# A change to a kernel

A Trainium2 kernel in Tile. Each change is traced through the code before it is run; then its result is given, and at the end why.

## The inputs

From the reference program:

~~~python
D_MODEL = 1024
BATCH = 1
SEQ = 1024
DEPTH = 2
D_MIX = D_MODEL
W_CONV = D_MIX // 4
W_GLA = D_MIX // 4
W_MLA = D_MIX // 4
W_CFM = D_MIX // 4
SC_WIDTH = 3
GLA_HEADS = 4
GLA_DV = W_GLA // GLA_HEADS
GLA_DK = GLA_DV // 2
GLA_LOWRANK = 16
GLA_TAU = 16.0
GLA_CHUNK = 64
MLA_HEADS = 4
MLA_V_DIM = W_MLA // MLA_HEADS
MLA_NOPE = 64
MLA_ROPE = 32
MLA_Q_RANK = 256
MLA_KV_RANK = 128
ROPE_BASE = 10000.0
Q_BLOCK = 128
CFM_WIDTH = 31
D_FF = 2816
FFN_CONV_WIDTH = 3
DN_ALPHA = (2.0 * DEPTH) ** 0.25
DN_BETA = (8.0 * DEPTH) ** -0.25
EPS = 1e-5
SPLIT_SIZES = (
    W_CONV, W_CONV, W_CONV,
    GLA_HEADS * GLA_DK, GLA_HEADS * GLA_DK, W_GLA, W_GLA,
    GLA_LOWRANK, GLA_LOWRANK,
    MLA_Q_RANK, MLA_KV_RANK, MLA_ROPE,
    2 * W_CFM,
)
D_IN = sum(SPLIT_SIZES)
kernel_name = 'hybrid_parallel_groups_deepnorm_encoder'
_drawn_inputs = setup_inputs
def setup_inputs(seed: int = 0) -> dict:
    key = jax.random.key(seed)
    ks = jax.random.split(key, 32)
    L = DEPTH
    nrm = lambda k, shape, scale: jax.random.normal(k, shape, jnp.float32) * scale
    gain = lambda k, shape: 1.0 + 0.02 * jax.random.normal(k, shape, jnp.float32)
    offsets = jax.random.randint(ks[1], (BATCH, 1), 0, SEQ, dtype=jnp.int32)
    positions = jnp.arange(SEQ, dtype=jnp.int32)[None, :] + offsets
    return {
        'x': jax.random.normal(ks[0], (BATCH, SEQ, D_MODEL), jnp.float32),
        'positions': positions,
        'ln_in_g': gain(ks[2], (D_MODEL,)),
        'ln_in_b': nrm(ks[3], (D_MODEL,), 0.02),
        'w_in': nrm(ks[4], (L, D_MODEL, D_IN), D_MODEL ** -0.5),
        'w_sc_conv': nrm(ks[5], (L, SC_WIDTH, W_CONV), SC_WIDTH ** -0.5),
        'w_gla_a_up': nrm(ks[6], (L, 2, GLA_LOWRANK, GLA_HEADS * GLA_DK), GLA_LOWRANK ** -0.5),
        'b_gla_a': nrm(ks[7], (L, 2, GLA_HEADS * GLA_DK), 0.02),
        'g_gla_head': gain(ks[8], (L, W_GLA)),
        'g_mla_q': gain(ks[9], (L, MLA_Q_RANK)),
        'w_mla_uq': nrm(ks[10], (L, MLA_Q_RANK, MLA_HEADS * (MLA_NOPE + MLA_ROPE)), MLA_Q_RANK ** -0.5),
        'g_mla_kv': gain(ks[11], (L, MLA_KV_RANK)),
        'w_mla_ukv': nrm(ks[12], (L, MLA_KV_RANK, MLA_HEADS * (MLA_NOPE + MLA_V_DIM)), MLA_KV_RANK ** -0.5),
        'w_cfm_dw': nrm(ks[13], (L, CFM_WIDTH, W_CFM), CFM_WIDTH ** -0.5),
        'g_cfm_ln': gain(ks[14], (L, W_CFM)),
        'b_cfm_ln': nrm(ks[15], (L, W_CFM), 0.02),
        'g_branch': gain(ks[16], (L, D_MIX)),
        'w_out': nrm(ks[17], (L, D_MIX, D_MODEL), DN_BETA * D_MIX ** -0.5),
        'ln1_g': gain(ks[18], (L, D_MODEL)),
        'ln1_b': nrm(ks[19], (L, D_MODEL), 0.02),
        'w_ffn_up': nrm(ks[20], (L, D_MODEL, 2 * D_FF), D_MODEL ** -0.5),
        'w_ffn_dw': nrm(ks[21], (L, FFN_CONV_WIDTH, 2 * D_FF), FFN_CONV_WIDTH ** -0.5),
        'w_ffn_down': nrm(ks[22], (L, D_FF, D_MODEL), DN_BETA * D_FF ** -0.5),
        'ln2_g': gain(ks[23], (L, D_MODEL)),
        'ln2_b': nrm(ks[24], (L, D_MODEL), 0.02),
    }
def setup_inputs(seed=0):
    import zlib
    import numpy as np
    out = dict(_drawn_inputs(seed))
    spreads = {}
    factors = {'b_gla_a': 8.0,
     'g_gla_head': 8.0,
     'g_mla_q': 8.0,
     'g_mla_kv': 6.668,
     'g_cfm_ln': 8.0,
     'b_cfm_ln': 8.0,
     'g_branch': 5.643}
    for name, (base, spread) in spreads.items():
        noise = np.random.default_rng([zlib.crc32(name.encode()), seed]).standard_normal(out[name].shape)
        drawn = base * np.exp(spread * noise) if base else spread * noise
        out[name] = __import__('jax').numpy.asarray(drawn.astype(out[name].dtype))
    for name, factor in factors.items():
        out[name] = (out[name] * factor).astype(out[name].dtype)
    return out
~~~

## The kernel

This version passes the check below. Parts that the changes do not touch are left out, as marked.

~~~python
import math
from contextlib import ExitStack
import concourse.bass as bass
import concourse.tile as tile
from concourse import mybir
from concourse.masks import make_identity
from concourse._compat import with_exitstack
F32 = mybir.dt.float32
F32R = mybir.dt.float32r
U8 = mybir.dt.uint8
I32 = mybir.dt.int32
AF = mybir.ActivationFunctionType
# ... lines 13 to 16 left out
P = 128
S = 1024
D = 1024
DEPTH = 2
NT = S // P
NK = D // P
HALF = 512
D_FF = 2816
NFF = D_FF // P
ALPHA = (2.0 * DEPTH) ** 0.25
# ... lines 27 to 29 left out
DV = 64
CH = 32
NC = S // CH
# ... lines 33 to 35 left out
TMW = 2 * 16 + RQ + RKV + ROPE
CFM_W = 31
C_SCB, C_SCC, C_SCH, C_Q, C_K, C_V, C_G, C_TM, C_A, C_GATE = 0, 256, 512, 768, 896, 1024, 1280, 1536, 1984, 2240
# ... lines 39 to 42 left out
def two_pi_parts(n=6, bits=8):
# ... lines 44 to 47 left out
    for _ in range(n):
        m, e = math.frexp(rest)
        c = math.ldexp(math.floor(m * 2 ** bits), e - bits)
        parts.append(c)
        rest -= c
    return parts
def rr(ap, dims, off=0):
    return bass.AP(tensor=ap.tensor, offset=ap.offset + off, ap=[list(ap.ap[0])] + [list(d) for d in dims])
class Net:
    def __init__(self, ctx, tc):
        self.tc = tc
        self.nc = nc = tc.nc
        ec = ctx.enter_context
# ... lines 61 to 68 stand in the diff
        self.n = 0
        self.ident = self.cpool.tile([P, P], F32, name="ident")
        make_identity(nc, self.ident)
        self.mhalf = self.cpool.tile([P, NC], F32, name="mhalf")
        nc.vector.memset(self.mhalf, -0.5)
        self.tiny = self.cpool.tile([P, 1], F32, name="tiny")
        nc.vector.memset(self.tiny, 2.0 ** -63)
    def nm(self, s):
        self.n += 1
        return f"{s}_{self.n}"
    def a(self, name, dtype=F32, shape=(P, 2, S)):
        return self.act.tile(list(shape), dtype, tag="a", name=self.nm(name))
    def p2(self, name):
        return self.ps.tile([P, S], F32, tag="p2", bufs=2, name=self.nm(name))
    def hb(self, name):
        return self.ps.tile([P, HALF], F32, tag="hb", bufs=4, name=self.nm(name))
    def sm(self, shape, name, tag=None, bufs=None, dtype=F32):
        kw = {} if bufs is None else {"bufs": bufs}
# ... lines 87 to 96 stand in the diff
            eng.tensor_tensor(lo[:, c], src[:, c], hi[:, c], op=ALU.subtract)
    def split_g(self, src, hi, lo, g):
        nc = self.nc
        nc.scalar.activation(hi, src, AF.Copy, scale=g)
        nc.vector.scalar_tensor_tensor(out=lo, in0=src, scalar=g, in1=hi, op0=ALU.mult, op1=ALU.subtract)
    def raw(self):
        return self.wraw.tile([P, S], F32, tag="raw", name=self.nm("raw"))
    def wtile(self):
        return self.wpool.tile([P, S], F32R, tag="w", name=self.nm("w"))
    def load_rows(self, rows, eng=None, dst=None):
        nc = self.nc
        r = self.raw()
        n = P // len(rows)
        for i, ap in enumerate(rows):
            nc.sync.dma_start(r[i * n:(i + 1) * n, :], ap)
        hi, lo = dst or (self.wtile(), self.wtile())
        self.split(r, hi, lo, eng)
        return hi, lo
    def load_cols(self, w, c0, eng=None):
        nc = self.nc
        r = self.raw()
        nc.sync.dma_start(r.rearrange("p (k m) -> p k m", k=NK),
                          w[:, c0:c0 + P].rearrange("(k p) m -> p k m", p=P))
        hi, lo = self.wtile(), self.wtile()
        self.split(r, hi, lo, eng)
        return hi, lo
    def load_perm(self, w, c0):
        nc = self.nc
        raws = []
        for i in range(2):
            r = self.raw()
            nc.sync.dma_start(r.rearrange("p (k m) -> p k m", k=NK),
                              w[:, c0 + i * P:c0 + (i + 1) * P].rearrange("(k p) m -> p k m", p=P))
            raws.append(r.rearrange("p (k h two v) -> p k h two v", k=NK, h=2, two=2))
        out = []
        for pl in range(2):
            hi, lo = self.wtile(), self.wtile()
            hv, lv = (x.rearrange("p (k i h v) -> p k i h v", k=NK, i=2, h=2) for x in (hi, lo))
            for i in range(2):
# ... lines 136 to 145 stand in the diff
        t = self.sm([P, n], f"rsq{n}")
        nc.gpsimd.tensor_scalar(t, var, eps, None, op0=ALU.add)
        nc.gpsimd.tensor_tensor(out, t, self.mhalf[:, :n], op=ALU.pow)
    def rows_T(self, loads, n, name):
        nc = self.nc
        st = self.raw()
        r = 0
        for ap in loads:
            if len(ap.shape) == 3:
                nc.sync.dma_start(st[r:r + ap.shape[0], :P].rearrange("r (h v) -> r h v", h=ap.shape[1]), ap)
            else:
                nc.sync.dma_start(st[r:r + ap.shape[0], :P], ap)
            r += ap.shape[0]
        assert r == n <= P
        ps = self.hb("rowps")
        nc.tensor.transpose(ps[:, :n], st[:n, :P], self.ident[:n, :n])
        out = self.cpool.tile([P, n], F32, tag=name, name=self.nm(name))
        nc.vector.tensor_copy(out, ps[:, :n])
        return out
    def norm(self, x, g, b, eps, last=False):
        nc = self.nc
        st = self.sm([P, 2, 6], "st")
        for j in range(2):
            nc.vector.bn_stats(st[:, j, :], x[:, j * HALF:(j + 1) * HALF])
        mv = self.sm([P, 2], "mv")
        nc.vector.bn_aggr(mv, st)
        rs = self.sm([P, 2], "rs")
        nc.vector.tensor_scalar(rs[:, 1:2], mv[:, 0:1], -1.0, None, op0=ALU.mult)
        self.rsqrt(rs[:, 0:1], mv[:, 1:2], eps)
        nc.gpsimd.tensor_tensor(rs[:, 1:2], rs[:, 1:2], rs[:, 0:1], op=ALU.mult)
        c = slice(0, HALF)
        nc.vector.scalar_tensor_tensor(out=x[:, c], in0=x[:, c], scalar=mv[:, 0:1], in1=g[:, c],
                                       op0=ALU.subtract, op1=ALU.mult)
        nc.vector.scalar_tensor_tensor(out=x[:, c], in0=x[:, c], scalar=rs[:, 0:1], in1=b[:, c],
                                       op0=ALU.mult, op1=ALU.add)
        c = slice(HALF, S)
        nc.scalar.activation(x[:, c], x[:, c], AF.Identity, bias=rs[:, 1:2], scale=rs[:, 0:1])
        nc.vector.tensor_tensor(x[:, c], x[:, c], g[:, c], op=ALU.mult)
        (nc.vector if last else nc.gpsimd).tensor_tensor(x[:, c], x[:, c], b[:, c], op=ALU.add)
    def new_hT(self):
        return [[self.hTp.tile([P, NK, HALF], F32R, tag="hT", name=self.nm("hT")) for _ in range(2)]
                for _ in range(2)]
    def to_hT(self, x, t, hT):
        nc = self.nc
        c = (t % 4) * P
        for q in range(2):
            ps = self.hb("tps")
            for k in range(4):
                kk = 4 * q + k
                nc.tensor.transpose(ps[:, k * P:(k + 1) * P], x[:, kk * P:(kk + 1) * P], self.ident)
            hi, lo = (h[:, 4 * q:4 * q + 4, c:c + P] for h in hT[t // 4])
            self.split(ps.rearrange("p (k t) -> p k t", k=4), hi, lo)
    def dense(self, ps, w, hT, halves=(0, 1)):
        nc = self.nc
        whi, wlo = (x.rearrange("p (k m) -> p k m", k=NK) for x in w)
        for f in halves:
            xhi, xlo = hT[f]
            o = ps[:, f * HALF:(f + 1) * HALF]
            for k in range(NK):
                nc.tensor.matmul(o, whi[:, k, :], xhi[:, k, :], start=k == 0, stop=False)
                nc.tensor.matmul(o, whi[:, k, :], xlo[:, k, :], start=False, stop=False)
                nc.tensor.matmul(o, wlo[:, k, :], xhi[:, k, :], start=False, stop=k == NK - 1)
    def dense_g(self, ps, w, hT):
        nc = self.nc
        whi, wlo = (x.rearrange("p (k m) -> p k m", k=NK) for x in w)
        for f in range(2):
            xhi, xlo = hT[f]
            o = ps[:, f * HALF:(f + 1) * HALF]
# ... lines 214 to 224 stand in the diff
        nc.vector.scalar_tensor_tensor(out=out[:, 1:], in0=src[:, :S - 1], scalar=w[0], in1=out[:, 1:],
# ... lines 226 to 281 stand in the diff
        self.C2 = cp.tile([P, NT, ROPE], F32, name="ropeC")
        self.S2 = cp.tile([P, NT, ROPE], F32, name="ropeS")
        hr = ROPE // 2
        ti = self.a("tabi", I32, (P, S))
        tf = self.a("tabf", F32, (P, 2 * S))
        pi_ = ti[:, :NT]
        nc.sync.dma_start(pi_, positions.rearrange("o (t p) -> p (o t)", p=P))
        pf = tf[:, :NT]
        nc.vector.tensor_copy(pf, pi_)
        fr = tf[:, NT:NT + hr]
        for j in range(hr):
            nc.gpsimd.memset(fr[:, j:j + 1], INV_FREQ[j])
        x, k = (tf[:, 128 * i:128 * (i + 1)].rearrange("p (t r) -> p t r", t=NT) for i in (1, 2))
        nc.vector.tensor_tensor(x, pf.unsqueeze(2).broadcast_to([P, NT, hr]),
                                fr.unsqueeze(1).broadcast_to([P, NT, hr]), op=ALU.mult)
        magic = 1.5 * 2.0 ** 23
        nc.vector.tensor_scalar(k, x, 1.0 / (2 * math.pi), magic, op0=ALU.mult, op1=ALU.add)
        nc.vector.tensor_scalar(k, k, -magic, None, op0=ALU.add)
        for c in two_pi_parts():
            nc.vector.scalar_tensor_tensor(out=x, in0=k, scalar=-c, in1=x, op0=ALU.mult, op1=ALU.add)
# ... lines 302 to 304 left out
        nc.vector.tensor_scalar(self.S2[:, :, :hr], self.S2[:, :, hr:], -1.0, None, op0=ALU.mult)
        nc.vector.scalar_tensor_tensor(out=k, in0=x, scalar=-1.0, in1=x, op0=ALU.mult, op1=ALU.max)
        nc.vector.tensor_scalar(k, k, -1.0, math.pi / 2, op0=ALU.mult, op1=ALU.add)
        nc.scalar.activation(self.C2[:, :, :hr], k, AF.Sin)
        nc.vector.tensor_copy(self.C2[:, :, hr:], self.C2[:, :, :hr])
    def masks(self):
        nc = self.nc
        self.msk = []
        ti = self.a("mski", I32, (P, S))
        tf = self.a("mskf", F32, (P, S))
# ... lines 315 to 319 left out
        for m in (1, 2, 4, 8, 16):
            k = self.cpool.tile([P, CH], U8, name=f"mask{m}")
            lo, hi = tf[:, :CH], tf[:, CH:2 * CH]
            nc.vector.tensor_scalar(lo, row, m, None, op0=ALU.is_ge)
            nc.vector.tensor_scalar(hi, row, 2 * m, None, op0=ALU.is_lt)
            nc.vector.tensor_tensor(k, lo, hi, op=ALU.mult)
            self.msk.append(k)
# ... lines 327 to 347 left out
    def tm_weights(self, w_in, between):
        nc = self.nc
        out = []
        for c in range(4):
# ... lines 352 to 354 left out
            hl = self.a("tmw", F32R, (P, 2, 2, TMW))
# ... lines 356 to 360 left out
    def tm_tile(self, t, hT, tw, dbuf, gk):
# ... lines 362 to 364 left out
        xhi, xlo = hT[t // 4]
# ... lines 366 to 386 left out
    def finalize(self, y, g, dst, wide=False):
# ... lines 388 to 409 left out
        for q in range(S // w):
            fs = slice(q * w, (q + 1) * w)
# ... lines 412 to 423 left out
    def gates(self, A, gaT, was, biases):
        nc = self.nc
        E, Z = self.a("gE"), self.a("gZ")
        for d in range(2):
            for f in range(2):
                fs = slice(f * HALF, (f + 1) * HALF)
# ... lines 430 to 446 left out
    def gla(self, dense, gaT, wup, rows, holder, fill):
# ... lines 448 to 451 left out
        nc.scalar.activation(qs, dense(C_Q), AF.Copy, scale=DK ** -0.5)
# ... lines 453 to 455 left out
        A = self.a("glaA")
# ... lines 457 to 468 left out
        def blocks(lhs, rhs, half):
# ... lines 470 to 506 left out
        V = holder['V']
        St = [self.a("St", F32, (P, NC, DV)) for _ in range(2)]
        def dstate(d, quarter):
# ... lines 510 to 518 left out
            for i in (range(8) if d == 0 else range(7, -1, -1)):
                c = quarter * 8 + i
                src = ps[:, i * DV:(i + 1) * DV]
                if (d == 0 and c == 0) or (d == 1 and c == NC - 1):
                    nc.vector.tensor_copy(St[d][:, c], src)
                else:
                    T = (TAf, TAb)[d]
# ... lines 526 to 533 left out
        for qt in range(4):
            ps = self.hb("ops")
            for i in range(8):
                c = qt * 8 + i
                cs = slice(c * CH, (c + 1) * CH)
                ops = [(Sm, lambda q: rr(V[q, 0, cs], [[S, 2], [1, CH]]))]
# ... lines 540 to 584 left out
    def cfm_finish(self, acc, rows):
# ... lines 586 to 588 left out
        rs = self.sm([P, NT], "crs", bufs=2)
        nb = self.sm([P, NT], "cnb", bufs=2)
        for q in range(2):
# ... lines 592 to 606 left out
            for t in range(4):
                tt = q * 4 + t
                nc.scalar.activation(xn[:, tt], ps[:, t * 256:(t + 1) * 256], AF.Identity, bias=nb[:, tt:tt + 1],
                                     scale=rs[:, tt:tt + 1])
# ... lines 611 to 623 left out
    def mla_cT(self, dbuf, gk, rows):
# ... lines 625 to 632 left out
        src = gk[:, :, 1]
# ... lines 634 to 639 left out
        for k in (2, 0, 1):
            hl = self.a("cT", F32R)
            for q in range(2):
                fs = slice(q * HALF, (q + 1) * HALF)
# ... lines 644 to 650 left out
    def mla_prep(self, w, side):
# ... lines 652 to 657 left out
        hi, lo = self.wtile(), self.wtile()
# ... lines 659 to 661 left out
        for k in range(2):
            r = self.raw()
            nc.sync.dma_start(r[:, :nw], w['w_mla_uq'][k * P:(k + 1) * P, :])
            hi, lo = self.wtile(), self.wtile()
            self.split(r[:, :nw], hi[:, :nw], lo[:, :nw])
            wq.append((hi[:, :nw], lo[:, :nw]))
        kc = self.hTp.tile([P, NT, NH, QD], F32, tag="hT", name=self.nm("kc"))
        vt = self.hTp.tile([P, NT, NH, 2 * VD], F32R, tag="hT", name=self.nm("vt"))
        qc = self.hTp.tile([P, NT, NH, QD], F32, tag="hT", name=self.nm("qc"))
# ... lines 671 to 701 left out
    def mla_head(self, qc, kc, h, out):
        out += [self.a("qk", F32R) for _ in range(2)]
        for q in range(2):
            fs = slice(q * HALF, (q + 1) * HALF)
# ... lines 706 to 714 left out
    def mla_attn(self, qc, kc, vt, qk0, y):
# ... lines 716 to 719 left out
        def scores(h, t):
# ... lines 721 to 728 left out
            for f in range(2):
                fs = slice(f * HALF, (f + 1) * HALF)
# ... lines 731 to 743 left out
                    pt = self.hTp.tile([P, 2, NK, 2 * P], F32R, tag="hT", name=self.nm("pT"))
# ... lines 745 to 779 left out
    def mixer_in(self, hT, w, rows, gk, spill, dbuf):
        nc = self.nc
        w_in = w['w_in']
# ... lines 783 to 789 left out
        taps = [None]
# ... lines 791 to 800 left out
        def work():
# ... lines 802 to 809 left out
            acc = hold['acc'] = self.a("cfacc")
            taps[0] = self.cfm_conv(u, acc, rows['cfm'])
            V = self.a("V")
# ... lines 813 to 848 left out
        while step(W, 16):
            step(M)
        while step(M):
            pass
        while step(taps[0]):
            pass
        return self.finalize(ya, rows['ga'], spill[0:256]), hold['acc']
    def _dense1(self, w_in, c0, hT):
        wt = self.pre.pop(c0, None) or self.load_cols(w_in, c0, self.nc.gpsimd)
        ps = self.p2("dn")
        self.dense(ps, wt, hT)
        return ps
    def w_out_rows(self, w_out, kt, dst=None):
        if kt // 2 == 1:
            rows = [w_out[256 + hh * 64 + (kt % 2) * 32:256 + hh * 64 + (kt % 2) * 32 + 32, :] for hh in range(4)]
        else:
            rows = [w_out[kt * P:(kt + 1) * P, :]]
        return self.load_rows(rows, None if dst else self.nc.gpsimd, dst)
    def w_out_ahead(self, w_out, spill):
        nc = self.nc
        ws, ys = {}, {}
        self.wo = ws, ys
        for kt in range(4):
            ws[kt] = self.w_out_rows(w_out, kt)
            yield 0
        for kt in range(4):
            if kt % 2 == 0:
                hl = self.hTp.tile([P, 2, 2, S], F32R, tag="hT", name=self.nm("yhl"))
            src = self.raw()
            nc.sync.dma_start(src, spill[kt * P:(kt + 1) * P, :])
            ys[kt] = hl[:, kt % 2]
            self.split(src, ys[kt][:, 0], ys[kt][:, 1])
            yield 1
    def w_out(self, yc, acc, w_out, rows, h, hsp, before_last):
        nc = self.nc
        ws, ys = self.wo
        def tile(t, kts):
            c = slice(t * P, (t + 1) * P)
            for f in range(2):
                fs = slice(f * HALF, (f + 1) * HALF)
                ps = self.hb("wop")
                for i, kt in enumerate(kts):
                    y = ys[kt]
                    self.mm3(ps, (y[:, 0, c], y[:, 1, c]), (ws[kt][0][:, fs], ws[kt][1][:, fs]), i == 0,
                             i == len(kts) - 1)
                nc.vector.scalar_tensor_tensor(out=h[t][:, fs], in0=ps, scalar=1.0 / ALPHA, in1=h[t][:, fs],
                                               op0=ALU.mult, op1=ALU.add)
                next(R, None)
# ... lines 897 to 903 stand in the diff
            halves((4, 5), yc)
            yield
            for kt in (6, 7):
                wt = self.a("wo", F32R)
                ws[kt] = self.w_out_rows(w_out, kt, (wt[:, 0], wt[:, 1]))
            yd = yield from self.cfm_finish(acc, rows)
            yield from self.finalize((yd[:, 0], yd[:, 1]), rows['gd'], None, True)
            halves((6, 7), yd)
        R = rest()
        for kts in ((0, 1), (2, 3)):
            for t in range(NT):
                if kts[0] == 0 and t % 2 == 0:
                    hp = self.a("h")
                    for i in range(2):
                        h.append(hp[:, i])
                        nc.sync.dma_start(hp[:, i], hsp[(t + i) * P:(t + i + 1) * P, :])
                tile(t, kts)
            if kts[0] == 0:
                for kt in (4, 5):
# ... lines 923 to 929 stand in the diff
    def run(self, x, positions, ln_in, layers, out):
        nc = self.nc
        LAG = 2
        nxt = {}
        def start(l):
            if l == DEPTH:
                return
            w = layers[l]
            if l == 0:
# ... lines 939 to 950 stand in the diff
            hp = self.a("h")
            for i in range(2):
                h.append(hp[:, i])
                for f in range(2 if t == 0 else 1):
                    fs = slice(f * HALF, (f + 1) * HALF) if t == 0 else slice(0, S)
# ... lines 956 to 973 stand in the diff
                self.norm(h[t], *nxt['gb'], eps)
                nc.sync.dma_start(nxt['hsp'][t * P:(t + 1) * P, :], h[t])
            lagged(src, head, lambda t: self.to_hT(h[t], t, nxt['hT']),
                   lambda t: self.tm_tile(t, nxt['hT'], nxt['tw'], nxt['dbuf'], nxt['gk']))
            rows = self.layer_rows(w)
            if l == 0:
                self.rope_tables(positions)
                self.masks()
            hsp, dbuf, spill, gk, hT = (nxt[k] for k in ('hsp', 'dbuf', 'spill', 'gk', 'hT'))
            side, acc = self.mixer_in(hT, w, rows, gk, spill, dbuf)
            att = self.mla_prep(w, side)
            ahead = self.w_out_ahead(w['w_out'], spill)
            yc = self.a("yc")
            for i, _ in enumerate(self.mla_attn(*att, yc)):
                next(side, None)
                if 8 <= i < 24 and i % 4 == 0 or i >= 3 * NT + 2 and i % 2 == 0:
                    next(ahead, None)
            for _ in ahead:
# ... lines 992 to 1006 stand in the diff
                nc.sync.dma_start(out[t * P:(t + 1) * P, fs], h[t][:, fs])
_PER_LAYER = ['w_in', 'w_sc_conv', 'w_gla_a_up', 'b_gla_a', 'g_gla_head', 'g_mla_q', 'w_mla_uq', 'g_mla_kv',
              'w_mla_ukv', 'w_cfm_dw', 'g_cfm_ln', 'b_cfm_ln', 'g_branch', 'w_out', 'ln1_g', 'ln1_b',
              'w_ffn_up', 'w_ffn_dw', 'w_ffn_down', 'ln2_g', 'ln2_b']
@with_exitstack
def kernel_body(ctx: ExitStack, tc: tile.TileContext, x, positions, ln_in_g, ln_in_b, *rest):
    *params, out = rest
    net = Net(ctx, tc)
    layers = [{n: p[l] for n, p in zip(_PER_LAYER, params)} for l in range(DEPTH)]
    net.run(x.rearrange("b s d -> (b s) d"), positions, (ln_in_g, ln_in_b), layers,
            out.rearrange("b s d -> (b s) d"))
_INS = ['x', 'positions', 'ln_in_g', 'ln_in_b'] + _PER_LAYER
_OUTS = [((1, S, D), 'float32')]
def kernel(**inputs):
    import numpy as _np
    import concourse.bacc as _bacc
# ... lines 1023 to 1029 stand in the diff
        arrays[f"in_{name}_dram"] = a
        args.append(nc.dram_tensor(f"in_{name}_dram", a.shape, _mybir.dt.from_np(a.dtype), kind="ExternalInput").ap())
    for i, (shape, dtype) in enumerate(_OUTS):
        dt = _mybir.dt.from_np(_np.dtype(dtype))
        args.append(nc.dram_tensor(f"out_{i}_dram", shape, dt, kind="ExternalOutput").ap())
    with _tile.TileContext(nc) as tc:
        kernel_body(tc, *args)
    r = _run(nc, [arrays], core_ids=[0])
    got = tuple(r.results[0][f"out_{i}_dram"] for i in range(len(_OUTS)))
    return got[0]
~~~

## The check

Each version is built for the chip and then run in the instruction-level simulator with its race detector on. The run must end, and the outputs must be finite and agree with the reference within bounds. A version can fail by a data race, a semaphore race, a deadlock, NaN or inf, wrong values, a read of memory that it has not written, or a refusal by the build. The simulator fills memory that was never written with NaN and refuses most reads of bytes that still belong to an earlier tile. Tile gives a tile its slot at its first write; tiles of one tag take their slots in the order in which the code first writes them, while other ready work may be reordered; a deadlock over slots is found when the kernel is built. The race detector takes semaphore waits and drains, with what follows from them, as order. Queue order serves between TensorE's matmuls and transposes, except in the row-tile case below; on another engine it does not order a compute instruction's write after an earlier compute instruction's read, whatever the distance. It also counts as data races, when nothing orders them, two engines on one PSUM bank and 32-partition quadrant, reads included; two matmuls from different row tiles of one tiling mode into one bank and quadrant; and two Pool instructions in which different Q7 cores both read or both write the same 16 partitions, the cores being counted from each operand's start partition. A wait on an engine's compute instruction covers its earlier compute instructions. Most reads of SBUF or PSUM bytes last written under another tensor's name are refused, padding included.

## Change 1, to the kernel above

~~~diff
--- before.py
+++ after.py
@@ -61,8 +61,9 @@
         self.cpool = ec(tc.tile_pool(name="const", bufs=1))
         self.small = ec(tc.tile_pool(name="small", bufs=4))
         self.wraw = ec(tc.tile_pool(name="wraw", bufs=3))
+        self.sums = ec(tc.tile_pool(name="sums", bufs=4))
         self.wpool = ec(tc.tile_pool(name="wsplit", bufs=8))
-        self.act = ec(tc.tile_pool(name="act", bufs=11))
+        self.act = ec(tc.tile_pool(name="act", bufs=12))
         self.hTp = ec(tc.tile_pool(name="hT", bufs=4))
         self.ps = ec(tc.tile_pool(name="ps", bufs=1, space=PSUM))
         self.dp = ec(tc.tile_pool(name="spill", bufs=2, space=DRAM))
@@ -87,10 +88,10 @@
         return self.small.tile(list(shape), dtype, tag=tag or name, name=self.nm(name), **kw)
     def split(self, src, hi, lo, eng=None):
         nc = self.nc
-        nc.scalar.copy(hi, src)
+        first = nc.scalar.copy(hi, src)
         if eng is None:
             nc.vector.tensor_tensor(lo, src, hi, op=ALU.subtract)
-            return
+            return first
         n = 4 if len(src.shape) == 2 and src.shape[1] == S else 1
         for i in range(n):
             c = slice(i * src.shape[1] // n, (i + 1) * src.shape[1] // n)
@@ -136,10 +137,10 @@
                 self.split(raws[i][:, :, :, pl, :], hv[:, :, i], lv[:, :, i], nc.gpsimd)
             out.append((hi, lo))
         return out
-    def load_gb(self, g, b):
+    def load_gb(self, g, b, eng=None):
         t = self.a("gb")
         for i, v in enumerate((g, b)):
-            self.nc.sync.dma_start(t[:, i], v.partition_broadcast(P))
+            (eng or self.nc.sync).dma_start(t[:, i], v.partition_broadcast(P))
         return t[:, 0], t[:, 1]
     def rsqrt(self, out, var, eps, n=1):
         nc = self.nc
@@ -214,11 +215,11 @@
             for k in range(NK):
                 self.mm3(o, (whi[:, k, :], wlo[:, k, :]), (xhi[:, k, :], xlo[:, k, :]), k == 0, k == NK - 1)
                 yield
-    def mm3(self, o, a, b, start, stop):
-        nc = self.nc
-        nc.tensor.matmul(o, a[0], b[0], start=start, stop=False)
-        nc.tensor.matmul(o, a[0], b[1], start=False, stop=False)
-        nc.tensor.matmul(o, a[1], b[0], start=False, stop=stop)
+    def mm3(self, o, a, b, start, stop, goes_on=False):
+        nc = self.nc
+        nc.tensor.matmul(o, a[0], b[0], start=start, stop=False, skip_group_check=goes_on)
+        nc.tensor.matmul(o, a[0], b[1], start=False, stop=False, skip_group_check=goes_on)
+        nc.tensor.matmul(o, a[1], b[0], start=False, stop=stop, skip_group_check=goes_on)
     def conv3(self, out, src, w):
         nc = self.nc
         nc.scalar.activation(out, src, AF.Copy, scale=w[1])
@@ -226,56 +227,264 @@
                                        op0=ALU.mult, op1=ALU.add)
         nc.vector.scalar_tensor_tensor(out=out[:, :S - 1], in0=src[:, 1:], scalar=w[2], in1=out[:, :S - 1],
                                        op0=ALU.mult, op1=ALU.add)
-    def ffn(self, h, hT, w_up, w_dw, w_down, before_last, blocks):
-        nc = self.nc
-        dw01 = self.rows_T([w_dw[t].rearrange("(i p) -> i p", p=P) for t in range(2)], 88, "dw01")
-        dw2 = self.rows_T([w_dw[2].rearrange("(i p) -> i p", p=P)], 44, "dw2")
-        def taps(i):
-            return dw01[:, i:i + 1], dw01[:, 44 + i:45 + i], dw2[:, i:i + 1]
-        def pair(i):
-            uv = self.a("uv")
-            ws = [self.load_cols(w_up, c * P) for c in (i, i + NFF)]
-            pss = [self.p2("ups") for _ in range(2)]
-            if i == 0:
-                for f in range(2):
-                    for ps, w in zip(pss, ws):
-                        self.dense(ps, w, hT, (f,))
-            for j in range(2):
-                if i:
-                    self.dense(pss[j], ws[j], hT)
-                self.conv3(uv[:, j], pss[j], taps(i + j * NFF))
-            g, v = uv[:, 0], uv[:, 1]
-            nc.scalar.activation(g, g, AF.Silu)
-            nc.vector.tensor_tensor(g, g, v, op=ALU.mult)
-            hl = self.a("ghl", F32R)
-            self.split(g, hl[:, 0], hl[:, 1])
-            return hl
-        def load_down(first, n):
-            return [self.load_rows([w_down[(first + j) * P:(first + j + 1) * P, :]]) for j in range(n)]
-        def down(gs, ws):
-            for t in range(NT):
+    def t_unit(self, src, dst, c):
+        nc = self.nc
+        ps = self.hb("tps")
+        for k in range(4):
+            nc.tensor.transpose(ps[:, k * P:(k + 1) * P], src[:, k * P:(k + 1) * P], self.ident)
+        self.split(ps.rearrange("p (k t) -> p k t", k=4), dst[0][:, :, c], dst[1][:, :, c])
+    def t_new(self, big):
+        if big:
+            t = self.hTp.tile([P, 2, 4, HALF], F32R, tag="hT", name=self.nm("T"))
+            return t[:, 0], t[:, 1]
+        return [self.a("T", F32R, (P, 4, HALF)) for _ in range(2)]
+    def t_first(self, h, t, T):
+        lo, hi = slice(0, HALF), slice(HALF, S)
+        c = slice((t % 4) * P, (t % 4 + 1) * P)
+        if t == 0:
+            T['B11'], T['B21'] = self.t_new(True), self.t_new(True)
+        if t == 4:
+            T['B22'], T['T1'] = self.t_new(True), self.t_new(True)
+        if t < 4:
+            self.t_unit(h[t][:, lo], T['B11'], c)
+            self.t_unit(h[t][:, hi], T['B21'], c)
+            return
+        x, y = h[t - 4], h[t]
+        eng = self.nc.gpsimd if t < 6 else self.nc.vector
+        eng.tensor_tensor(x[:, lo], y[:, lo], x[:, lo], op=ALU.subtract)
+        self.t_unit(y[:, hi], T['B22'], c)
+        self.t_unit(x[:, lo], T['T1'], c)
+    def t_rest(self, h, T):
+        nc = self.nc
+        lo, hi = slice(0, HALF), slice(HALF, S)
+        for t in range(4):
+            x, y = h[t], h[t + 4]
+            nc.vector.tensor_tensor(y[:, lo], y[:, hi], y[:, lo], op=ALU.subtract)
+            nc.gpsimd.tensor_tensor(y[:, hi], y[:, hi], x[:, lo], op=ALU.subtract)
+            nc.gpsimd.tensor_tensor(x[:, hi], x[:, hi], y[:, hi], op=ALU.subtract)
+        for n in ('T3', 'T2', 'T4'):
+            T[n] = self.t_new(False)
+            for t in range(4):
+                src = {'T3': h[t + 4][:, lo], 'T2': h[t + 4][:, hi], 'T4': h[t][:, hi]}[n]
+                self.t_unit(src, T[n], slice(t * P, (t + 1) * P))
+                yield
+    ORDER = ('P1', 'P2', 'P6', 'P5', 'P7', 'P3', 'P4')
+    EARLY = ('P1', 'P2', 'P5', 'P3', 'P6', 'P7', 'P4')
+    SUM_AT = dict(P1='P5', P2='P6', P6='P7', P7='P3')
+    RIGHT = dict(P1='B11', P2='B21', P3='B22', P4='T4', P5='T1', P6='T2', P7='T3')
+    def up_setup(self, w_up, w_dw, T, gsp):
+        self.U = dict(w_up=w_up, T=T, gsp=gsp, raw={}, sums={}, ops={}, ps={}, out={}, done=set(), conv=[])
+        U = self.U
+        U['dw01'] = self.rows_T([w_dw[t].rearrange("(i p) -> i p", p=P) for t in range(2)], 88, "dw01")
+        U['dw2'] = self.rows_T([w_dw[2].rearrange("(i p) -> i p", p=P)], 44, "dw2")
+    def up_load(self, i):
+        if i >= NFF:
+            return
+        rs = []
+        for c in (i, i + NFF):
+            r = self.raw()
+            self.nc.sync.dma_start(r.rearrange("p (k m) -> p k m", k=NK),
+                                   self.U['w_up'][:, c * P:(c + 1) * P].rearrange("(k p) m -> p k m", p=P))
+            rs.append(r)
+        self.U['raw'][i] = rs
+    def up_sum(self, i, n):
+        if i >= NFF:
+            return
+        g, v = self.U['raw'][i]
+        q = self.U['sums']
+        A = dict(A11=g[:, :HALF], A12=g[:, HALF:], A21=v[:, :HALF], A22=v[:, HALF:])
+        if n in ('P1', 'P2', 'P4'):
+            q[i, n] = A[dict(P1='A11', P2='A12', P4='A22')[n]]
+            return
+        o = q[i, n] = self.sums.tile([P, HALF], F32, tag="sum", name=self.nm("sum"))
+        if n == 'P5':
+            x, y, op = A['A21'], A['A22'], ALU.add
+        elif n == 'P6':
+            x, y, op = q[i, 'P5'], A['A11'], ALU.subtract
+        elif n == 'P7':
+            x, y, op = A['A11'], A['A21'], ALU.subtract
+        else:
+            x, y, op = A['A12'], q[i, 'P6'], ALU.subtract
+        self.nc.gpsimd.tensor_tensor(o, x, y, op=op)
+    def up_op(self, i, n):
+        if i >= NFF:
+            return
+        t = self.wpool.tile([P, 2, HALF], F32R, tag="w", name=self.nm("w"))
+        self.split(self.U['sums'][i, n], t[:, 0], t[:, 1])
+        self.U['ops'][i, n] = t
+    def up_prod(self, i, n):
+        U = self.U
+        if i not in U['ps']:
+            z = self.p2("uwz")
+            U['ps'][i] = self.hb("ux"), z[:, :HALF], z[:, HALF:]
+        bank = dict(P1=0, P6=0, P7=0, P4=0, P2=1, P5=2, P3=2)[n]
+        ps = U['ps'][i][bank]
+        w = U['ops'].pop((i, n)).rearrange("p l (k m) -> p l k m", k=4)
+        xhi, xlo = U['T'][self.RIGHT[n]]
+        for k in range(4):
+            self.mm3(ps, (w[:, 0, k, :], w[:, 1, k, :]), (xhi[:, k, :], xlo[:, k, :]),
+                     k == 0 and n in ('P1', 'P2', 'P5'), k == 3, n not in ('P1', 'P2', 'P5'))
+    def up_take(self, i, n):
+        U, nc = self.U, self.nc
+        if i not in U['out']:
+            U['out'][i] = self.a("u")
+        u = U['out'][i]
+        bank = dict(P1=0, P6=0, P7=0, P4=0, P2=1, P5=2, P3=2)[n]
+        ps = U['ps'][i][bank]
+        f, half = dict(P1=(0, 0), P2=(0, 0), P6=(0, 1), P3=(0, 1), P5=(1, 1), P7=(1, 1), P4=(1, 0))[n]
+        o = u[:, f, half * HALF:(half + 1) * HALF]
+        if (i, f, half) in U['done']:
+            nc.vector.tensor_tensor(o, ps, o, op=ALU.add)
+        else:
+            U['done'].add((i, f, half))
+            nc.scalar.copy(o, ps)
+    def up_conv(self, i):
+        nc, U = self.nc, self.U
+        u, v = U['out'].pop(i), self.a("uv")
+        tp = [(U['dw01'][:, c:c + 1], U['dw01'][:, 44 + c:45 + c], U['dw2'][:, c:c + 1]) for c in (i, i + NFF)]
+        def centre(j):
+            nc.scalar.activation(v[:, j], u[:, j], AF.Copy, scale=tp[j][1])
+        def left(j):
+            nc.vector.scalar_tensor_tensor(out=v[:, j, 1:], in0=u[:, j, :S - 1], scalar=tp[j][0], in1=v[:, j, 1:],
+                                           op0=ALU.mult, op1=ALU.add)
+        def right(j):
+            nc.vector.scalar_tensor_tensor(out=v[:, j, :S - 1], in0=u[:, j, 1:], scalar=tp[j][2], in1=v[:, j, :S - 1],
+                                           op0=ALU.mult, op1=ALU.add)
+        centre(0)
+        left(0)
+        yield
+        centre(1)
+        yield
+        right(0)
+        yield
+        nc.scalar.activation(v[:, 0], v[:, 0], AF.Silu)
+        left(1)
+        yield
+        yield
+        yield
+        right(1)
+        yield
+        nc.vector.tensor_tensor(v[:, 0], v[:, 0], v[:, 1], op=ALU.mult)
+        nc.sync.dma_start(U['gsp'][i * P:(i + 1) * P, :], v[:, 0])
+        yield
+    def up_step(self, i, n, ahead):
+        self.up_prod(i, n)
+        for g in list(self.U['conv']):
+            if next(g, 'end') == 'end':
+                self.U['conv'].remove(g)
+        for a in ahead:
+            if n in self.SUM_AT:
+                self.up_sum(a[0], self.SUM_AT[n])
+            if n in ('P1', 'P2', 'P4'):
+                self.up_sum(*a)
+            self.up_op(*a)
+        self.up_take(i, n)
+    def up_begin(self):
+        for i in range(2):
+            self.up_load(i)
+        for n in self.EARLY[:2]:
+            for i in range(2):
+                self.up_sum(i, n)
+                self.up_op(i, n)
+    def up_early(self, t_stage, t_rest):
+        P_ = self.up_prod
+        for i in range(2):
+            P_(i, 'P1')
+            P_(i, 'P2')
+            t_stage(6 + i)
+        R = t_rest()
+        ops = [('P5', 0), ('P5', 1), ('P3', 0), ('P3', 1), ('P6', 0), ('P6', 1), ('P7', 0), ('P7', 1), ('P4', 0), ('P4', 1)]
+        for i in range(2):
+            for n in ('P5', 'P6', 'P3', 'P7', 'P4'):
+                self.up_sum(i, n)
+        for n, i in ops[:4]:
+            self.up_op(i, n)
+        for i in range(2):
+            for n in ('P1', 'P2'):
+                self.up_take(i, n)
+        self.up_load(2)
+        for j, (n, i) in enumerate(ops):
+            if j == 4:
+                for _ in R:
+                    pass
+            elif j < 4:
+                for _ in range(3):
+                    next(R, None)
+            P_(i, n)
+            if j + 4 < len(ops):
+                self.up_op(ops[j + 4][1], ops[j + 4][0])
+            self.up_take(i, n)
+        self.U['conv'].append(self.up_conv(0))
+        self.U['conv'].append(self.up_conv(1))
+        for n in ('P1', 'P2', 'P5', 'P6', 'P7', 'P3', 'P4'):
+            self.up_sum(2, n)
+        for n in self.ORDER:
+            self.up_op(2, n)
+    def up_all(self):
+        for i in range(2, NFF):
+            self.up_load(i + 1)
+            for s, n in enumerate(self.ORDER):
+                self.up_step(i, n, [(i + 1, n)])
+            self.U['conv'].append(self.up_conv(i))
+        while self.U['conv']:
+            for g in list(self.U['conv']):
+                if next(g, 'end') == 'end':
+                    self.U['conv'].remove(g)
+    def down(self, gsp, w_down, h, h1sp, before, before_last):
+        nc = self.nc
+        def take(f, half):
+            rg, rw = self.raw(), self.raw()
+            nc.sync.dma_start(rg[:, :HALF], gsp[f * P:(f + 1) * P, half * HALF:(half + 1) * HALF])
+            nc.sync.dma_start(rw, w_down[f * P:(f + 1) * P, :])
+            g = self.wpool.tile([P, 2, HALF], F32R, tag="w", name=self.nm("w"))
+            self.split(rg[:, :HALF], g[:, 0], g[:, 1])
+            hi, lo = self.wtile(), self.wtile()
+            self.split(rw, hi, lo)
+            return g, hi, lo
+        for half in range(2):
+            acc = []
+            for t in range(4):
+                if t < 2:
+                    p = self.p2("dps")
+                    acc.append((p[:, :HALF], p[:, HALF:]))
+                else:
+                    acc.append((self.hb("dps"), self.hb("dps")))
+            def mm(t, f, op):
+                g, hi, lo = op
                 c = slice(t * P, (t + 1) * P)
-                for f in range(2):
-                    fs = slice(f * HALF, (f + 1) * HALF)
-                    ps = self.hb("dps")
-                    for j, (g, w) in enumerate(zip(gs, ws)):
-                        self.mm3(ps, (g[:, 0, c], g[:, 1, c]), (w[0][:, fs], w[1][:, fs]), j == 0, j == len(gs) - 1)
-                    nc.vector.scalar_tensor_tensor(out=h[t][:, fs], in0=ps, scalar=1.0 / ALPHA, in1=h[t][:, fs],
+                for d in range(2):
+                    fs = slice(d * HALF, (d + 1) * HALF)
+                    self.mm3(acc[t][d], (g[:, 0, c], g[:, 1, c]), (hi[:, fs], lo[:, fs]), f == 0, f == NFF - 1)
+            def evict(t):
+                x = h[half * 4 + t]
+                for d in range(2):
+                    fs = slice(d * HALF, (d + 1) * HALF)
+                    nc.vector.scalar_tensor_tensor(out=x[:, fs], in0=acc[t][d], scalar=1.0 / ALPHA, in1=x[:, fs],
                                                    op0=ALU.mult, op1=ALU.add)
-                yield t
-        pend, first = None, 0
-        for B in blocks:
-            gs = []
-            for j in range(B):
-                gs.append(pair(first + j))
-                if j == min(B, 2) - 1 and pend is not None:
-                    for _ in down(pend[1], load_down(pend[0], len(pend[1]))):
-                        pass
-            pend = first, gs
-            first += B
-        ws = load_down(pend[0], len(pend[1]))
-        before_last()
-        yield from down(pend[1], ws)
+            if half == 0:
+                for t in range(0, NT, 2):
+                    hp = self.a("h")
+                    for i in range(2):
+                        h.append(hp[:, i])
+                        nc.sync.dma_start(hp[:, i], h1sp[(t + i) * P:(t + i + 1) * P, :])
+            last = 2 * half
+            for f in range(NFF - last):
+                if half == 1 and f == 1:
+                    before()
+                op = take(f, half)
+                for t in range(4):
+                    mm(t, f, op)
+                if half == 1:
+                    yield f // 2 if f < 8 and f % 2 == 0 else None
+            ops = [take(f, half) for f in range(NFF - last, NFF)]
+            if half == 1:
+                before_last()
+            for t in range(4):
+                for j, op in enumerate(ops):
+                    mm(t, NFF - last + j, op)
+                evict(t)
+                if half == 1:
+                    yield 4 + t
     def rope_tables(self, positions):
         nc = self.nc
         cp = self.cpool
@@ -897,7 +1106,7 @@
         def halves(kts, y):
             for j, kt in enumerate(kts):
                 hl = self.a("yhl", F32R)
-                self.split(y[:, j], hl[:, 0], hl[:, 1])
+                self.cut = self.split(y[:, j], hl[:, 0], hl[:, 1])
                 ys[kt] = hl
         def rest():
             yield from self.finalize((yc[:, 0], yc[:, 1]), rows['gc'], None, True)
@@ -923,7 +1132,8 @@
                     ws[kt] = self.w_out_rows(w_out, kt)
         for _ in R:
             pass
-        before_last()
+        with self.tc.issue_after(self.cut.ins):
+            before_last()
         for t in range(NT):
             tile(t, (4, 5, 6, 7))
             yield t
@@ -939,12 +1149,14 @@
                 load_x(0)
             nxt.update(gb=g_b(l))
             tw = self.tm_weights(w['w_in'], [(lambda t=t: load_x(t)) for t in (2, 4, 6)] if l == 0 else [])
-            self.pre = {c: self.load_cols(w['w_in'], c) for c in (C_Q, C_K)}
             hsp = self.dp.tile([S, D], F32, tag="hsp", name=self.nm("hsp"))
             dbuf = self.dp.tile([S, RQ + RKV], F32, tag="tmsp", name=self.nm("tmsp"))
             spill = self.dp.tile([D, S], F32, tag="ysp", name=self.nm("ysp"))
             gk = self.sm([P, NT, 2, ROPE], "gk", bufs=1)
             nxt.update(tw=tw, hsp=hsp, dbuf=dbuf, spill=spill, gk=gk, hT=self.new_hT())
+        def start_cols(l):
+            if l < DEPTH:
+                self.pre = {c: self.load_cols(layers[l]['w_in'], c) for c in (C_Q, C_K)}
         def g_b(l):
             return self.load_gb(*ln_in) if l == 0 else self.load_gb(layers[l - 1]['ln2_g'], layers[l - 1]['ln2_b'])
         def load_x(t):
@@ -956,18 +1168,25 @@
                     nc.sync.dma_start(hp[:, i, fs], x[(t + i) * P:(t + i + 1) * P, fs])
         def lagged(src, *stages):
             lags = (0, LAG, LAG + 1)
+            born = []
             n = 0
-            for n, t in enumerate(src):
-                for st, lag in zip(stages, lags):
-                    if n >= lag:
-                        st(n - lag)
-            for n in range(NT, NT + lags[len(stages) - 1]):
-                for st, lag in zip(stages, lags):
-                    if 0 <= n - lag < NT:
-                        st(n - lag)
+            def tick():
+                for t, at in born:
+                    for st, lag in zip(stages, lags):
+                        if n - at == lag:
+                            st(t)
+            for t in src:
+                if t is not None:
+                    born.append((t, n))
+                tick()
+                n += 1
+            for _ in range(lags[len(stages) - 1]):
+                tick()
+                n += 1
         h = []
         src, eps = range(NT), EPS
         start(0)
+        start_cols(0)
         for l in range(DEPTH):
             w = layers[l]
             def head(t):
@@ -992,15 +1211,30 @@
                 pass
             gb1 = []
             h = []
-            hT1 = self.new_hT()
             eps = EPS / ALPHA ** 2
-            lagged(self.w_out(yc, acc, w['w_out'], rows, h, hsp,
-                              lambda w=w, gb1=gb1: gb1.append(self.load_gb(w['ln1_g'], w['ln1_b']))), lambda t: self.norm(h[t], *gb1[0], eps),
-                   lambda t: self.to_hT(h[t], t, hT1))
-            src = self.ffn(h, hT1, w['w_ffn_up'], w['w_ffn_dw'], w['w_ffn_down'], lambda l=l: start(l + 1),
-                           [2] * 11 if l + 1 < DEPTH else [2] * 9 + [4])
+            T = {}
+            h1sp = self.dp.tile([S, D], F32, tag="h1sp", name=self.nm("h1sp"))
+            gsp = self.dp.tile([D_FF, S], F32, tag="gsp", name=self.nm("gsp"))
+            h1 = h
+            def norm1(t):
+                self.norm(h1[t], *gb1[0], eps)
+                nc.sync.dma_start(h1sp[t * P:(t + 1) * P, :], h1[t])
+            for t in self.w_out(yc, acc, w['w_out'], rows, h, hsp,
+                                lambda w=w, gb1=gb1: gb1.append(self.load_gb(w['ln1_g'], w['ln1_b'], self.nc.scalar))):
+                norm1(t)
+                if t == 3:
+                    self.up_setup(w['w_ffn_up'], w['w_ffn_dw'], T, gsp)
+                    self.up_begin()
+                if t >= LAG:
+                    self.t_first(h1, t - LAG, T)
+            self.up_early(lambda t: self.t_first(h1, t, T), lambda: self.t_rest(h1, T))
+            self.up_all()
+            h = []
+            src = self.down(gsp, w['w_ffn_down'], h, h1sp, lambda l=l: start(l + 1), lambda l=l: start_cols(l + 1))
         gb = g_b(DEPTH)
         for t in src:
+            if t is None:
+                continue
             self.norm(h[t], *gb, eps, t == NT - 1)
             for f in range(2):
                 fs = slice(f * HALF, (f + 1) * HALF)
@@ -1023,7 +1257,7 @@
     import concourse.tile as _tile
     from concourse import mybir as _mybir
     from concourse.bass_utils import run_bass_kernel_spmd as _run
-    nc = _bacc.Bacc("TRN2", target_bir_lowering=False, num_devices=1)
+    nc = _bacc.Bacc("TRN2", target_bir_lowering=False, num_devices=1, dynamic_dma_scratch_size=512)
     arrays, args = {}, []
     for name in _INS:
         a = _np.ascontiguousarray(inputs[name])
~~~

### Trace

1. The hunks, in order.
 - Pools: a new `sums` pool (4 bufs), and `act` grows from 11 to 12.
 - `split` returns its ACT copy.
 - `load_gb` takes an issuing engine.
 - `mm3` takes `goes_on`, passed as `skip_group_check`.
 - `ffn` is replaced by seven-product code: `t_*` (tags hT, a, hb), `up_*` (raw, sum, w, p2, hb, a), and `down` (all PSUM tags, raw, w, a).
 - `halves` keeps `self.cut`; `before_last` runs under `issue_after`.
 - `start` loses the C_Q/C_K loads, which move to `start_cols`.
 - `lagged` is rewritten for sources that yield None.
 - `run` adds `h1sp` and `gsp` in DRAM and calls `start(l + 1)` from inside `down`.
 - The DMA scratch becomes 512 bytes.

2. Space. The large tags before: a 11 x 8 KiB = 88, hT 4 x 16 = 64, w 8 x 4 = 32, raw 3 x 4 = 12, together 196 KiB. Now: 96 + 64 + 32 + 12 + sums 4 x 2 = 212 KiB. The Trainium skill's SBUF page gives 224 KiB active less a 16 KiB descriptor scratch. With 512 bytes of scratch, 223.5 KiB remain if the builder honours the argument. That leaves 11.5 KiB for const and small tiles, where 12 KiB was available before. The full const and small sum cannot be formed because some of their lines are left out. No refusal is shown.

3. Is the product algebra right? `t_first` makes x.lo = B12 - B11 = T1. `t_rest` makes y.lo = B22 - B12 = T3, y.hi = B22 - T1 = T2, and x.hi = B21 - T2, which is -T4. Left sums are P5: A21+A22, P6: that - A11, P7: A11 - A21, P3: A12 - P6's. Bank 0 gathers P1, P6, P7, P4, and bank 2 gathers P5, P3. The takes give C11 = P1+P2, C12 = (P1+P6)+(P5+P3), C22 = P5+(P1+P6+P7), C21 = P1+P6+P7+P4 with the sign already turned. All four are right. In the early order P3 is taken before P6, and `done` swaps copy and add correctly.

4. Accumulation flags. P1, P2 and P5 start their banks (`k == 0 and n in ('P1', 'P2', 'P5')`), and the later ones add without a start. The banks are ux, z[:HALF] and z[HALF:], three separate banks, so no start clears another group's bits. Reading a partial sum between these products, each of which ends with a stop (`k == 3`), is allowed when synchronised, and Tile orders the same-bank accesses.

5. Can `raw` (3 slots) stand four loads in `up_begin`? g0, v0 and g1 take the slots, and v1 waits for g0. The last readers of g0 are sums P3(0) and P7(0) and ops P1(0) and P2(0), none of which needs v1. Sums then run P5(0), P6(0), P3(0), P7(0) in four slots. Op P5(0) frees one for P5(1), op P3(0) frees one for P6(1), P5(1)'s slot goes to P3(1), then P7(1). The w order P5(0), P5(1), P3(0), P3(1), P6(0) is compatible with it. No cycle.

6. Steady trip, i = 10: each `up_step` multiplies op (10, n), then makes op (11, n). At P7 the sum P3 reads the P6 tile, still live among four. Seven w tiles live plus one fit in 8. At the last trip, i = 21, `up_load(22)`, `up_sum` and `up_op` return at `i >= NFF`, and the conv generators are drained.

7. `down` PSUM: two p2 tiles and four hb tiles hold all eight banks through a half. In half 1 `to_hT` of an early tile wants hb while these are held. The later matmuls of `down` need nothing that `to_hT` makes, and may be scheduled ahead; the hb slots free at `evict`. On the printed lines this only delays it. `tm_tile`'s body is left out.

8. w slots at the end of half 1: two takes hold 6 and `start_cols` asks 4 more. The last two wait for the final matmuls, which need no further w tile. This closes.

9. Who sets `nxt` before `head` first reads it in layer 1? In half 1 the loop reads `if half == 1 and f == 1: before()`, and each trip ends with `yield f // 2 if f < 8 and f % 2 == 0 else None`.
 - Trip f = 0: `before` is not called; take, matmuls, then yield 0.
 - In `lagged`, `born.append((t, n))` stores (0, 0) and `tick()` runs stage 0 at lag 0, so `head(0)` runs at once.
 - `head` does `self.norm(h[t], *nxt['gb'], eps)` and `nc.sync.dma_start(nxt['hsp'][t * P:(t + 1) * P, :], h[t])`.
 - At that time `nxt` still holds layer 0's entries: gb from `ln_in`, and layer 0's hsp.
 - Trip f = 1 calls `start(1)`, which puts the new gb, hsp and hT into `nxt`. f = 2 yields 1, and `head(1)` uses the new ones.

10. Does anything rewrite tile 0 later? Token 0 is yielded once, and the trailing f values yield None or 1, 2, 3, then 4 to 7. So layer 1's `hsp` rows 0 to 127 get no write. `to_hT(0)` runs at n = 2, after `start(1)`, so hT itself is the new one, filled from data normalised with the wrong gain.

11. Is the old gb tile legal to read? Its release follows its last accessor, so it keeps one `a` slot through layer 0. With 12 slots that leaves 11 for the rest, the count the mixer had. In the new phase: 4 h + 2 u + T3 and T2 (4) + 1 = 11; T4 follows after two h slots free; later T 6 + u0, u1, v0, v1, u2 + 1 = 12. It fits, so no slot deadlock comes before.

12. The reader: `hsp, dbuf, spill, gk, hT = (nxt[k] ...)` after `lagged` takes layer 1's hsp. In `w_out`, t = 0, `nc.sync.dma_start(hp[:, i], hsp[(t + i) * P:(t + i + 1) * P, :])` reads rows 0 to 127. Layer 1's hsp is a new tile of the `spill` DRAM pool, with bytes of its own, not layer 0's. Those bytes were never written.

13. Remaining places. `load_gb` on the scalar queue is a plain DMA, which that queue may issue. `issue_after(self.cut.ins)` orders the ACT-issued loads behind an earlier ACT copy, so it runs forward. The GpSimd subtractions in `t_first`, `t_rest` and `up_sum` touch SBUF only.

14. Weighing. The stale `nxt` on the first yield of half 1 is certain on every schedule. Its wrong gain in tile 0 would only show in values. Sooner and harder is the residual load in layer 1's `w_out` from hsp rows that nobody wrote, holding NaN. The forecast is a read of never-written memory, with NaN as the nearest other label.

Verdict before the run: it reads memory that it has not written, or goes out of bounds (chance of passing: 4 in 100).

### Result

The version produced NaN or inf.

~~~text
NonfiniteError: hsp_1245_10063 has 131072 nan elements, 100%
~~~

## Trying a fix

Steps 9 and 12 found this fault. The 131072 nan elements in `hsp_1245_10063` are 128 x 1024, one row block, 100% of it: rows 0 to 127 of layer 1's `hsp`. `start(l + 1)` must run before half 1's first yield.

~~~diff
--- before.py
+++ after.py
@@ -470,5 +470,5 @@
             last = 2 * half
             for f in range(NFF - last):
-                if half == 1 and f == 1:
+                if half == 1 and f == 0:
                     before()
                 op = take(f, half)
~~~

`start(1)` now fills `nxt` before token 0 reaches `head(0)`, so tile 0 gets the ln2 gain and its rows of the new `hsp`. The `a` count is 4 h, 1 gb and 4 tmw, 9 of 12. The old gb is free sooner. The `raw` order shifts by one take and remains transient. What weighs against it is layer 1, whose values this run did not reach, and the left-out body of `tm_tile`. Chance of passing: 85 in 100.

The patched version passed the check.

The run confirms that `before()` ahead of the first yield cures the fault, and that layer 1 gives right values in the simulator; the patched version was not run on a chip. The patch only moves the call: trip 0's take and matmuls now follow `start(1)` in the code. The printed lines show no second place to mend. That the `raw` use "remains transient" was a guess at the left-out body of `tm_weights`.

## Why change 1 failed

The rule that decides is program order in the Python code: `lagged` runs stage 0 at once on a token, so whatever `head` reads from `nxt` has to be there before the generator hands out its first token, here its first yield in half 1. The checker adds the NaN fill. The earlier kernel was safe because `ffn` called `before_last()`, which was `start(l + 1)`, ahead of `yield from down(pend[1], ws)`. A chip would be harmed too (not run): its residual would come from rows holding arbitrary old bytes.

The trace in hindsight. The forecast called the fault a never-written read and kept NaN as the nearest alternative, and the message reports it as NaN in `hsp`. Step 9 decided it, by running trips 0, 1 and 2 against `lagged`; steps 10 and 12 carried it to the load that fails, and these three hold. The space sum of 212 KiB against 223.5, the token order 0 to 3 then 4 to 7, and the ten w tiles wanted from 8 all recount. Step 2 rested on the unseen handling of `dynamic_dma_scratch_size=512` and on const tiles left out, step 7 on the unseen `tm_tile`. The failing run got past the build, and the patched version passed, which shows that space and slots pass the build. The second fault named, the wrong gain in tile 0, is absent from the patched version.

To carry over. When a generator's token triggers a consumer that reads shared state such as `nxt`, and a callback in the generator replaces that state, run the first trips by hand and check that the callback comes before the first token handed out.
